# A change to a kernel

A Trainium2 kernel in raw Bass. Each change is traced through the code before it is run; then its result is given, and at the end why.

## The inputs

From the reference program:

~~~python
D_MODEL = 2048
BATCH = 1
SEQ = 256
DEPTH = 1
DEC_BATCH = 8
DEC_SEQ = 8
PAST_LEN = 2048
PAGE_SIZE = 128
HEAD_DIM = 128
CONV_WIDTH = (D_MODEL * 3) // 8
POOL_WIDTH = D_MODEL // 4
CHUNK_WIDTH = D_MODEL - CONV_WIDTH - POOL_WIDTH
CONV_K = 3
CHUNK = 128
N_CHUNK_HEADS = CHUNK_WIDTH // HEAD_DIM
POOL_WINDOWS = (2, 4, 8, 16)
N_POOL_GROUPS = len(POOL_WINDOWS)
POOL_GROUP_DIM = POOL_WIDTH // N_POOL_GROUPS
POOL_BUF = max(POOL_WINDOWS) - 1
IN_WIDTH = 3 * CONV_WIDTH + 2 * CHUNK_WIDTH + POOL_WIDTH
N_EXPERT_GROUPS = 4
EXPERTS_PER_GROUP = 4
N_EXPERTS = N_EXPERT_GROUPS * EXPERTS_PER_GROUP
TOP_K_EXPERT = 2
D_EXPERT = D_MODEL // 4
ALPHA = (2 * DEPTH) ** 0.25
BETA = (8 * DEPTH) ** -0.25
LN_EPS = 1e-5
kernel_name = "hybrid_conv_chunkmlp_pool_hmoe_step"
_drawn_inputs = setup_inputs
def setup_inputs(seed: int = 0) -> dict:
    key = jax.random.key(seed)
    ks = jax.random.split(key, 26)
    f = jnp.float32
    nrm = lambda k, s: jax.random.normal(k, s, f)
    return {
        "x_prompt": nrm(ks[0], (BATCH, SEQ, D_MODEL)),
        "x_sample": nrm(ks[1], (DEC_BATCH, DEC_SEQ, D_MODEL)),
        "state_conv": nrm(ks[2], (DEPTH, DEC_BATCH, CONV_K - 1, CONV_WIDTH)),
        "state_pool": nrm(ks[3], (DEPTH, DEC_BATCH, POOL_BUF, POOL_WIDTH)),
        "w_in": nrm(ks[4], (DEPTH, D_MODEL, IN_WIDTH)) * D_MODEL ** -0.5,
        "conv_w": nrm(ks[5], (DEPTH, CONV_K, CONV_WIDTH)) * CONV_K ** -0.5,
        "sgu_ln_g": 1.0 + 0.1 * nrm(ks[6], (DEPTH, CHUNK_WIDTH)),
        "sgu_ln_b": 0.01 * nrm(ks[7], (DEPTH, CHUNK_WIDTH)),
        "sgu_w": nrm(ks[8], (DEPTH, N_CHUNK_HEADS, CHUNK, CHUNK)) * CHUNK ** -0.5,
        "sgu_b": 1.0 + 0.1 * nrm(ks[9], (DEPTH, N_CHUNK_HEADS, CHUNK)),
        "pool_w": nrm(ks[10], (DEPTH, N_POOL_GROUPS, POOL_GROUP_DIM, POOL_GROUP_DIM)) * POOL_GROUP_DIM ** -0.5,
        "pool_scale": 1.0 + 0.1 * nrm(ks[11], (DEPTH, POOL_WIDTH)),
        "w_out": nrm(ks[12], (DEPTH, D_MODEL, D_MODEL)) * (D_MODEL ** -0.5 * BETA),
        "ln1_g": 1.0 + 0.1 * nrm(ks[13], (DEPTH, D_MODEL)),
        "ln1_b": 0.01 * nrm(ks[14], (DEPTH, D_MODEL)),
        "router_group_w": nrm(ks[15], (DEPTH, D_MODEL, N_EXPERT_GROUPS)) * D_MODEL ** -0.5,
        "router_group_b": 0.01 * nrm(ks[16], (DEPTH, N_EXPERT_GROUPS)),
        "router_expert_w": nrm(ks[17], (DEPTH, D_MODEL, N_EXPERTS)) * D_MODEL ** -0.5,
        "router_expert_b": 0.01 * nrm(ks[18], (DEPTH, N_EXPERTS)),
        "expert_w_gate": nrm(ks[19], (DEPTH, N_EXPERTS, D_MODEL, D_EXPERT)) * D_MODEL ** -0.5,
        "expert_w_up": nrm(ks[20], (DEPTH, N_EXPERTS, D_MODEL, D_EXPERT)) * D_MODEL ** -0.5,
        "expert_w_down": nrm(ks[21], (DEPTH, N_EXPERTS, D_EXPERT, D_MODEL)) * (D_EXPERT ** -0.5 * BETA),
        "ln2_g": 1.0 + 0.1 * nrm(ks[22], (DEPTH, D_MODEL)),
        "ln2_b": 0.01 * nrm(ks[23], (DEPTH, D_MODEL)),
    }
def setup_inputs(seed=0):
    import zlib
    import numpy as np
    out = dict(_drawn_inputs(seed))
    spreads = {}
    factors = {'sgu_ln_b': 5.804,
     'ln1_b': 3.563,
     'router_group_b': 8.0,
     'router_expert_b': 14.886,
     'ln2_b': 5.779}
    for name, (base, spread) in spreads.items():
        noise = np.random.default_rng([zlib.crc32(name.encode()), seed]).standard_normal(out[name].shape)
        drawn = base * np.exp(spread * noise) if base else spread * noise
        out[name] = __import__('jax').numpy.asarray(drawn.astype(out[name].dtype))
    for name, factor in factors.items():
        out[name] = (out[name] * factor).astype(out[name].dtype)
    return out
~~~

## The kernel

This version passes the check below. Parts that the changes do not touch are left out, as marked.

~~~python
import concourse.bass as bass
from concourse import mybir
FP32 = mybir.dt.float32
F32R = mybir.dt.float32r
INT32 = mybir.dt.int32
ALU = mybir.AluOpType
ACT = mybir.ActivationFunctionType
AXX = mybir.AxisListType.X
P = 128
ALPHA = 2 ** 0.25
EPS = 1e-5
class Tally:
    def __init__(self, sem):
        self.sem, self.value, self.base, self.per = sem, 0, 0, None
    def inc(self, instruction):
        instruction.then_inc(self.sem, 1)
        self.value = self.value + 1
        self.base += 1
        return self.value
    def enter(self, turn, per):
        self.start, self.per = self.base, per
        self.value = self.base + turn * per
    def leave(self, turns):
        assert self.base - self.start == self.per, (self.base - self.start, self.per)
        self.base = self.value = self.start + self.per * turns
def hybrid_trunk_kernel(nc, x_prompt, x_sample, state_conv, state_pool, w_in, conv_w, sgu_ln_g,
# ... lines 27 to 30 left out
    D = x_prompt.shape[2]
    SEQ = x_prompt.shape[1]
    NB, NT = x_sample.shape[0:2]
    NTOK = SEQ + NB * NT
    TILES = [(0, P), (P, P), (SEQ, NTOK - SEQ)]
    KT = D // P
    CONV = state_conv.shape[3]
    POOL = state_pool.shape[3]
    CHW = D - CONV - POOL
    CT, HT, PT = CONV // P, CHW // P, POOL // P
    PBUF = state_pool.shape[2]
    NG, NE = rg_w.shape[2], re_w.shape[2]
    EG = NE // NG
    F = w_gate.shape[3]
    FT = F // P
    GW = 2 * P
    CK = 8
    CH = CK * GW
    RING = 3
    G_P, G_V, G_U, G_H, G_C, G_B, G_O = 0, 2, 5, 8, 11, 14, 17
    G_END = G_O + D // GW
# ... lines 52 to 58 left out
    USE = {name: n for n, name in enumerate(uses)}
    USE_O = len(uses)
    USE_R = USE_O + 2 * (G_END - G_O)
    uses = ["bias"] + [f"r{i}{q}" for i in range(3) for q in range(4)] + ["lgT", "lg", "pos"]
    USE.update({name: USE_R + n for n, name in enumerate(uses)})
    C = 64
    ROUNDS = -(-NTOK // C)
    STEPS = ROUNDS * NE
    HD = D // 2
    HK = KT // 2
    FH = F // 2
    PAIRS = 4
    USES = PAIRS + FT
    BIG = 4096.0
    KB = 1024
    base = (nc.sbuf_base + 63) // 64 * 64
    def at(name, offset, shape, dt=FP32):
        return nc.alloc_sbuf_tensor_at(name, shape, dt, offset=base + offset, align_bytes=4)
    RAW0 = 0
    RING_HI = RAW0 + 6 * 8 * KB
    RING_LO = RING_HI + 24 * KB
    TOK0 = RING_LO + 24 * KB
    XA = TOK0 + 24 * KB
    XT_B = KT * NTOK * 4
    YT_HI0, YT_LO0 = XA + 2 * XT_B, XA + 3 * XT_B
    MISC = XA + 4 * XT_B
# ... lines 85 to 89 left out
    w_lo = [at(f"w_lo{s}", RING_LO + s * 8 * KB, [P, CH], F32R) for s in range(RING)]
    tok = at("tok", TOK0, [P, 3, D])
    brow = at("brow", TOK0, [P, 3, D])[64:65, 2, 0:HT * P].rearrange("p (h c) -> p h c", h=HT)
    xT_hi = at("xT_hi", XA, [P, KT, NTOK], F32R)
# ... lines 94 to 96 left out
    ROW = NTOK * 4
    T0 = RAW0 + 24 * KB
    ZW = 2 + SEQ + NB * (2 + NT)
    PW = PBUF + SEQ + NB * (PBUF + NT)
# ... lines 101 to 131 left out
    CO = MISC + PT * ROW
    ident = at("ident", CO, [P, P])
    before = at("before", CO + 512, [P, P])
# ... lines 135 to 150 left out
    rbias_all = at("rbias_all", XA + 48384, [1, NG + NE])
    yout = at("yout", XA + 16 * KB, [P, HD])
    onehot = at("onehot", XA + 54 * KB, [P, 3, 2, C])
    xg = at("xg", XA + 56 * KB, [P, HD])
    xgT = at("xgT", XA + 60 * KB, [P, HK, 2, C])
    aT = at("aT", XA + 64 * KB, [P, FT // 2, 2, C])
    silu = at("silu", XA + 65 * KB, [P, FH])
# ... lines 158 to 160 left out
    def little(name, shape, dt=FP32):
        n = 4
        for d in shape[1:]:
            n *= d
        t = at(name, small[0], shape, dt)
        small[0] += n
        assert small[0] <= CO
        return t
# ... lines 169 to 177 left out
    LG = NG + 1
# ... lines 179 to 195 left out
    ps = nc.alloc_psum_tensor("ps", [P, 8, 512], FP32)
    S = nc.alloc_semaphore
# ... lines 198 to 227 left out
    xg_ready = [S(f"xg_ready{i}") for i in range(3)]
    x1_ready = [S(f"x1_ready{i}") for i in range(3)]
    x1_stored = S("x1_stored")
    lgT_pad, lgT_ready, logits_ready = S("lgT_pad"), S("lgT_ready"), S("logits_ready")
# ... lines 232 to 236 left out
    xg_zero = S("xg_zero")
    gathered, scattered = S("gathered"), S("scattered")
    silu_ready, a_ready = S("silu_ready"), S("a_ready")
    aT_full, aT_ready = S("aT_full"), S("aT_ready")
    xgT_full, xgT_ready = S("xgT_full"), S("xgT_ready")
    lane_ready = S("lane_ready")
    y_read, yout_free = S("y_read"), S("yout_free")
# ... lines 244 to 253 left out
    x1_dram = nc.dram_tensor("x1_rows", (NTOK, D), FP32).ap()
    sum_dram = nc.dram_tensor("sum_rows", (NTOK, D), FP32).ap()
    x1_halves = x1_dram.rearrange("n (h d) -> (n h) d", h=2)
    sum_halves = sum_dram.rearrange("n (h d) -> (n h) d", h=2)
    def tb(n):
        return n % 2, n // 2 + 1
    def wait_read(eng, *names):
        for name in names:
            b, full = tb(USE[name])
            eng.wait_ge(tb_free[b], full)
    def wait_group_read(eng, g):
        eng.wait_ge(pair_free[g % 3], g // 3 + 1)
    win_v = w_in[0].rearrange("(p t) n -> p t n", t=KT)
    wout_v = w_out[0].rearrange("(j p) n -> p j n", p=P)
    COL_P, COL_V = 3 * CONV + 2 * CHW, 3 * CONV + CHW
    x_tiles = [x_prompt[0, 0:P, :], x_prompt[0, P:SEQ, :], x_sample.rearrange("b t d -> (b t) d")]
    HALF_O = (1, 0)
    def wait_alone(eng, sem, value, turns):
        eng.wait_ge(sem, value)
        eng.sem_inc(turns, 1)
# ... lines 274 to 291 left out
    def sp_program(sp):
        def load_x(i):
            m = TILES[i][1]
            sp.dma_start(tok[0:m, i, :], x_tiles[i]).then_inc(x_in[i], 16)
        load_x(0)
        load_x(1)
# ... lines 298 to 317 left out
        def out_chunk(c, k, h, col):
            wait_alone(sp, lo_ready, c - RING + 1, sp_turns)
            sp.dma_start(raw[k][:, :].rearrange("p (t n) -> p t n", t=CK),
                         wout_v[:, CK * h:CK * h + CK, col]).then_inc(raw_full[k], 16)
# ... lines 322 to 370 left out
    def pe_mixer(pe):
        def bank_of(n, add=0):
            b, full = tb(n)
            if n >= 2:
                pe.wait_ge(tb_free[b], full - 1 + add)
            return b, ps[:, TB0 + b, :]
        pe.wait_ge(pool_const, 6)
        for i, (t0, m) in enumerate(TILES):
            pe.wait_ge(x_in[i], 16)
            for q in range(4):
                b, bank = bank_of(USE[f"x{i}{q}"])
                for t in range(4):
                    last = pe.transpose(bank[:, P * t:P * t + m], tok[0:m, i, 4 * q + t::KT],
                                        ident[0:m, 0:m])
                last.then_inc(tb_full[b], 1)
        X, Y = (xT_hi, xT_lo), (yT_hi, yT_lo)
# ... lines 387 to 432 left out
        wait_group_read(pe, G_V + 2)
        for i, (t0, m) in enumerate(TILES):
            for q, heads in enumerate((range(0, 4), range(4, HT))):
                b, bank = bank_of(USE[f"v{i}{q}"])
                for h in heads:
                    last = pe.transpose(bank[0:m, P * (h % 4):P * (h % 4) + P], vT[:, h, t0:t0 + m],
                                        ident[:, :])
                last.then_inc(tb_full[b], 1)
# ... lines 441 to 491 left out
    def split_hi(act, c, turn=0, per=0):
        k = c % 3
        act.wait_ge(raw_full[k], 16 * (c // 3 + 1) + turn * (16 * per // 3))
        if c >= RING:
            act.wait_ge(w_used, c - RING + 1 + turn * per)
        act.activation(w_hi[k][:, :], raw[k][:, :], ACT.Copy).then_inc(hi_ready, 1)
    def split_lo(dve, c, turn=0, per=0):
        k = c % 3
        dve.wait_ge(hi_ready, c + 1 + turn * per)
        dve.tensor_tensor(w_lo[k][:, :], raw[k][:, :], w_hi[k][:, :].bitcast(FP32), ALU.subtract)\
           .then_inc(lo_ready, 1)
    def act_mixer(act):
        def copy_use(name, out, in_of):
            b, full = tb(USE[name])
            act.wait_ge(tb_full[b], full)
            act.activation(out, in_of(ps[:, TB0 + b, :]), ACT.Copy).then_inc(tb_free[b], 1)
        def copy_group(g, out):
            pair = g % 3
            act.wait_ge(w_used, 2 * g + 2)
            act.activation(out, ps[:, 2 * pair:2 * pair + 2, 0:NTOK], ACT.Copy)\
               .then_inc(pair_free[pair], 1)
        def y_hi(first, n):
            act.activation(yT_hi[:, first:first + n, :], tmp[:, 0:n, :], ACT.Copy).then_inc(yhi_ready, 1)
        for i, (t0, m) in enumerate(TILES):
            for q in range(4):
                if (i, q) == (1, 2):
                    split_hi(act, 0)
                b, full = tb(USE[f"x{i}{q}"])
                act.wait_ge(tb_full[b], full)
                act.activation(xT_hi[:, 4 * q:4 * q + 4, t0:t0 + m],
                               ps[:, TB0 + b, :].rearrange("p (t c) -> p t c", t=4)[:, :, 0:m],
                               ACT.Copy).then_inc(xhi_ready, 1)
        def sample_new(g2, width, hist):
            return g2.rearrange("p j (b t) -> p j b t", b=NB)[:, :, :, hist:hist + NT]
        for g in range(G_O + 1):
# ... lines 527 to 529 left out
            if g in (1, 2):
# ... lines 531 to 539 left out
                for f in range(2):
                    out = pext[:, 2 * k + f, PBUF + SEQ:PW].rearrange("p (b t) -> p b t", b=NB)
                    last = act.activation(out[:, :, PBUF:PBUF + NT],
                                          ps[:, 2 * k + f, SEQ:NTOK].rearrange("p (b t) -> p b t", b=NB),
                                          ACT.Copy)
                    last.then_inc(pair_free[k] if f else act_step, 1)
            if g == 2:
                copy_use("par", parT[:, :], lambda bank: bank[:, 0:3 * CT + PT])
                for j in range(PT):
# ... lines 549 to 551 left out
                    act.activation(out[:, :, 0:PBUF],
                                   ps[:, TB0 + b, P * j:P * j + NB * PBUF].rearrange("p (b t) -> p b t", b=NB),
                                   ACT.Copy).then_inc(tb_free[b] if j == PT - 1 else act_step, 1)
                copy_use("sconv", zstate[:, :, :],
                         lambda bank: bank[:, 0:CT * 2 * NB].rearrange("p (j c) -> p j c", j=CT))
# ... lines 557 to 576 left out
            if g == 6:
                for i, (t0, m) in enumerate(TILES):
                    copy_use(f"v{i}0", vtok[0:m, i, 0:4 * P], lambda bank: bank[0:m, :])
                    copy_use(f"v{i}1", vtok[0:m, i, 4 * P:CHW], lambda bank: bank[0:m, 0:CHW - 4 * P])
# ... lines 581 to 613 left out
        def copy_out_group(k, turn=0):
            g = G_O + k
            pair = g % 3
            act.wait_ge(w_used, 2 * g + 2 + 6 * turn)
            if k >= 3 or not isinstance(turn, int):
                b, full = tb(USE_O + 2 * k + 1)
                act.wait_ge(tb_full[b], full - 3 + 3 * turn)
            act.activation(mixT[k % 3][:, :, :], ps[:, 2 * pair:2 * pair + 2, 0:NTOK], ACT.Copy)\
               .then_inc(pair_free[pair], 1)
# ... lines 623 to 633 left out
    def dve_mixer(dve):
        steps = Tally(dve_step)
        def link(instruction):
            dve.wait_ge(dve_step, steps.inc(instruction))
        def y_lo(first, n, count):
            dve.wait_ge(yhi_ready, count)
            dve.tensor_tensor(yT_lo[:, first:first + n, :], tmp[:, 0:n, :],
                              yT_hi[:, first:first + n, :].bitcast(FP32), ALU.subtract)\
               .then_inc(ylo_ready, 1)
            dve.wait_ge(ylo_ready, count)
        def norm_scale():
            dve.tensor_scalar(vstd[:, :], vmv[:, :, 1], EPS, None, ALU.add).then_inc(var_ready, 1)
# ... lines 646 to 648 left out
        link(dve.reciprocal(rcount[:, :], rcount[:, :]))
        for i, (t0, m) in enumerate(TILES):
            for q in range(4):
                if (i, q) == (1, 2):
                    split_lo(dve, 0)
                b, full = tb(USE[f"x{i}{q}"])
                dve.wait_ge(xhi_ready, 4 * i + q + 1)
                dve.tensor_tensor(xT_lo[:, 4 * q:4 * q + 4, t0:t0 + m],
                                  ps[:, TB0 + b, :].rearrange("p (t c) -> p t c", t=4)[:, :, 0:m],
                                  xT_hi[:, 4 * q:4 * q + 4, t0:t0 + m].bitcast(FP32), ALU.subtract)\
                   .then_inc(tb_free[b], 1)
        def samples(t, j, hist):
            return t[:, j, hist + SEQ:].rearrange("p (b t) -> p b t", b=NB)
        def new(t):
            return t[:, SEQ:NTOK].rearrange("p (b t) -> p b t", b=NB)
        for g in range(G_O + 2):
# ... lines 665 to 667 left out
            if g == 2:
# ... lines 669 to 672 left out
                for n, dst in enumerate((sum_a, sum_b, sum_a, sum_b)):
# ... lines 674 to 690 left out
                    if n < PT - 1:
                        link(last)
                    else:
                        last.then_inc(diff_ready, 1)
                    src = dst
# ... lines 696 to 704 left out
            if g == 6:
                dve.wait_ge(gb_in, 32)
                for i, (t0, m) in enumerate(TILES):
                    wait_read(dve, f"v{i}0", f"v{i}1")
                    for q in range(2):
# ... lines 710 to 713 left out
                link(dve.reciprocal(vrstd[:, :], vrstd[:, :]))
                for i, (t0, m) in enumerate(TILES):
                    link(dve.scalar_tensor_tensor(out=vtok[0:m, i, :], in0=vtok[0:m, i, :],
                                                  scalar=vmv[0:m, i, 0:1], in1=sg_g[0:m, :],
# ... lines 718 to 775 left out
        def residual(k, turn=0):
            n = USE_O + 2 * k
            col = slice(GW * k, GW * (k + 1)) if isinstance(turn, int) else \
                bass.ds(turn * (3 * GW) + GW * k, GW)
            b, full = tb(n)
            dve.wait_ge(tb_full[b], full + 3 * turn)
            dve.scalar_tensor_tensor(out=tok[:, 0:2, col], in0=tok[:, 0:2, col], scalar=ALPHA,
                                     in1=ps[:, TB0 + b, :].rearrange("p (i c) -> p i c", i=2),
                                     op0=ALU.mult, op1=ALU.add).then_inc(tb_free[b], 1)
            b2, full2 = tb(n + 1)
            dve.wait_ge(tb_full[b2], full2 + 3 * turn)
            dve.scalar_tensor_tensor(out=tok[0:64, 2, col], in0=tok[0:64, 2, col], scalar=ALPHA,
                                     in1=ps[0:64, TB0 + b2, 0:GW], op0=ALU.mult, op1=ALU.add)\
               .then_inc(tb_free[b2], 1)
            dve.wait_ge(tb_free[b], full + 3 * turn)
            dve.wait_ge(tb_free[b2], full2 + 3 * turn)
            kk = k if isinstance(turn, int) else 3 * turn + k
            for i, (t0, m) in enumerate(TILES):
                out = xstats[0:m, i, bass.ds(kk, 1), :].rearrange("p a b -> p (a b)") \
                    if not isinstance(turn, int) else xstats[0:m, i, kk, :]
                steps.inc(dve.bn_stats(out, tok[0:m, i, col]))
        with dve.Fori(0, 2) as s:
            steps.enter(s, 9)
# ... lines 799 to 815 left out
        dve.wait_ge(dve_step, steps.value)
        for i, (t0, m) in enumerate(TILES):
            link(dve.bn_aggr(vmv[0:m, i, :], xstats[0:m, i, :, :].rearrange("p a b -> p (a b)")))
        norm_scale()
# ... lines 820 to 824 left out
    def each_expert(eng, r, step):
        with eng.Fori(0, NE - 1) as e:
            step(r * NE + e, e, False)
        step(r * NE + NE - 1, NE - 1, True)
    def each_round(eng, one_round):
        one_round(0)
        eng.wait_ge(facts_ready, 1)
        most = eng.value_load(fullest[0:1, 0:1], min_val=0, max_val=NTOK)
        with eng.If(most > C):
            with eng.Fori(1, ROUNDS) as r:
                with eng.If(most > r * C):
                    one_round(r)
    gate_v = w_gate[0].rearrange("e (h p c) f -> p e h c f", h=2, c=HK)
    up_v = w_up[0].rearrange("e (h p c) f -> p e h c f", h=2, c=HK)
    down_v = w_down[0].rearrange("e (j p) d -> p e j d", p=P)
    def sp_expert(sp, n, e, first):
        one = bass.ds(e, 1)
        for j in range(PAIRS):
            if not first:
                wait_alone(sp, ring_used, j + 1 - USES + n * USES, sp_turns)
            elif j == 1:
# ... lines 846 to 850 left out
                  .then_inc(gu_full[j], 16)
        for f in range(FT):
            if not first:
                wait_alone(sp, ring_used, PAIRS + f + 1 - USES + n * USES, sp_turns)
            sp.dma_start(down_w[f][:, :].rearrange("p (j d) -> p j d", j=1),
                         down_v[:, one, f, :].rearrange("p e d -> p e d")).then_inc(down_full[f], 16)
    def sp_experts(sp):
        sp.wait_ge(ylo_ready, 7)
        sp.wait_ge(small_out, 16 * (4 + NB))
        sp_expert(sp, 0, 0, True)
        with sp.Fori(1, NE) as e:
            sp_expert(sp, e, e, False)
        sp.wait_ge(facts_ready, 1)
        most = sp.value_load(fullest[0:1, 0:1], min_val=0, max_val=NTOK)
        with sp.If(most > C):
            with sp.Fori(1, ROUNDS) as r:
                with sp.If(most > r * C):
                    with sp.Fori(0, NE) as e:
                        sp_expert(sp, r * NE + e, e, False)
    def sp_finish(sp):
        sp.dma_start(lng[:, :], ln2_g[0:1, :].to_broadcast([P, D])).then_inc(ln2_in, 16)
        sp.dma_start(lnb[:, :], ln2_b[0:1, :].to_broadcast([P, D])).then_inc(ln2_in, 16)
        sp.wait_ge(experts_done, 1)
        for i, (t0, m) in enumerate(TILES):
            for h in range(2):
                col = slice(D // 2 * h, D // 2 * (h + 1))
                sp.dma_start(tok[0:m, i, col], sum_dram[t0:t0 + m, col]).then_inc(fin_in[i][h], 16)
        y_tiles = [y_prompt[0, 0:P, :], y_prompt[0, P:SEQ, :], y_sample.rearrange("b t d -> (b t) d")]
        for i, (t0, m) in enumerate(TILES):
            sp.wait_ge(fin_ready[i], 1)
            sp.dma_start(y_tiles[i], tok[0:m, i, :]).then_inc(y_out, 16)
        sp.wait_ge(y_out, 16 * 3)
        sp.wait_ge(copy_out, 16)
        sp.wait_ge(small_out, 16 * (4 + NB))
    def pool_experts(pool):
        pool.wait_ge(ylo_ready, 7)
        for k, src in enumerate((ln1_g, ln1_b)):
            pool.dma_start(gb_nat[:, k, :], src[0].rearrange("(p t) -> p t", t=KT)).then_inc(gb_nat_in, 16)
        pool.iota(token_i[:, :], [[P, 3]], base=-int(BIG), channel_multiplier=1).then_inc(pool_const, 1)
        pool.affine_select(out=earlier[:, :, :], in_=ones[:, 0:16].rearrange("p (j i) -> p j i", j=4),
                           compare_op=ALU.is_gt, fill=0.0, base=0, pattern=[[1, 4], [-1, 4]],
                           channel_multiplier=0).then_inc(pool_const, 1)
        pool.wait_ge(pool_const, 13)
        pool.tensor_copy(token[:, :], token_i[:, :]).then_inc(pool_const, 1)
        pool.iota(lane_i[:, :], [[0, 1]], base=0, channel_multiplier=1).then_inc(lane_ready, 1)
        pool.wait_ge(lane_ready, 1)
        pool.tensor_copy(lane[:, :], lane_i[:, :]).then_inc(lane_ready, 1)
        pool.wait_ge(lane_ready, 2)
        pool.tensor_scalar(row_base[:, :], lane[:, :], float(C), 2.0 * BIG, ALU.is_ge, ALU.add)\
            .then_inc(lane_ready, 1)
        pool.wait_ge(w_used, CHUNKS1)
        pool.memset(xg[:, :], 0.0).then_inc(xg_zero, 1)
        pool.wait_ge(xg_zero, 1)
        pool.sem_inc(yout_free, 1)
        pool.memset(lgT[:, NTOK:3 * P], 0.0).then_inc(lgT_pad, 1)
        pool.wait_ge(gb_in, 64)
        for i in (0, 2):
            m = TILES[i][1]
            pool.wait_ge(xg_ready[i], 1)
            pool.tensor_tensor(tok[0:m, i, :], tok[0:m, i, :], lnb[0:m, :], ALU.add).then_inc(x1_ready[i], 1)
        pool.wait_ge(x1_stored, 16 * 3)
        def gather(n):
            wait_alone(pool, rows_ready, n + 1, pool_turns)
            pool.indirect_dma_start(
                out=xg[:, :], out_offset=None, in_=x1_halves,
                in_offset=bass.IndirectOffsetOnAxis(ap=gather_row[:, 0:1], axis=0),
                bounds_check=2 * NTOK - 1, oob_is_err=False).then_inc(gathered, 16)
        def step(n, e, last):
            if not last:
                gather(n + 1)
            if not (isinstance(n, int) and n == 0):
                wait_alone(pool, scattered, 16 * n, pool_turns)
                pool.sem_inc(yout_free, 1)
            pool.tensor_copy(result_row[:, :], result_rows[:, bass.ds(n, 1)])\
                .then_inc(result_row_ready, 1)
            wait_alone(pool, result_row_ready, n + 1, pool_turns)
            wait_alone(pool, y_read, n + 2, pool_turns)
            if isinstance(n, int) and n == 0:
                pool.wait_ge(base_stored, 16 * 3)
            pool.indirect_dma_start(
                out=sum_halves, out_offset=bass.IndirectOffsetOnAxis(ap=result_row[:, 0:1], axis=0),
                in_=yout[:, :], in_offset=None,
                bounds_check=2 * NTOK - 1, oob_is_err=False, compute_op=ALU.add).then_inc(scattered, 16)
            if last:
                wait_alone(pool, scattered, 16 * n + 16, pool_turns)
        def one_round(r):
            gather(r * NE)
            step(r * NE, 0, False)
            with pool.Fori(1, NE - 1) as e:
                step(r * NE + e, e, False)
            step(r * NE + NE - 1, NE - 1, True)
        each_round(pool, one_round)
        pool.sem_inc(experts_done, 1)
    def pool_finish(pool):
        pool.wait_ge(ln2_in, 32)
        for i in range(2):
            pool.wait_ge(fin_gain, i + 1)
            pool.tensor_tensor(tok[:, i, :], tok[:, i, :], lnb[:, :], ALU.add).then_inc(fin_ready[i], 1)
    GU, AT, Y, SLOT, COUNTS, XT = 0, 1, 2, 4, 5, 6
    def pe_router(pe):
        pe.wait_ge(rw_in, 16 * 4)
        pe.wait_ge(gb_nat_in, 16 * 2)
        b, full = tb(USE["bias"])
        pe.wait_ge(tb_free[b], full - 1)
        for w, col, n in ((rg_nat, 0, NG), (re_nat, NG, NE)):
            out = ps[0:1, TB0 + b, col:col + n]
            for kt in range(KT):
                pe.matmul(out, gb_nat[:, 1, kt:kt + 1], w[:, kt, :], start=(kt == 0), stop=False)
            last = pe.matmul(out, ones[0:1, 0:1], rbias[:, col:col + n], start=False, stop=True)
        last.then_inc(tb_full[b], 1)
        for i, (t0, m) in enumerate(TILES):
            pe.wait_ge(t_ready[i], 1)
            for q in range(4):
                b, full = tb(USE[f"r{i}{q}"])
                pe.wait_ge(tb_free[b], full - 1)
                for t in range(4):
                    last = pe.transpose(ps[:, TB0 + b, P * t:P * t + m], tok[0:m, i, 4 * q + t::KT],
                                        ident[0:m, 0:m])
                last.then_inc(tb_full[b], 1)
        pe.wait_ge(rw_ready, 2)
        pe.wait_ge(bias_ready, 1)
        wait_read(pe, "r22", "r23")
        b, full = tb(USE["lgT"])
        out = ps[0:NG + NE, TB0 + b, 0:NTOK]
        for kt in range(KT):
            pe.matmul(out, rw[:, kt, :], x1T[:, kt, :], start=(kt == 0), stop=False)
        for i, (t0, m) in enumerate(TILES):
            last = pe.matmul(out[:, t0:t0 + m], rbias_all[:, :], ones[0:1, 0:m], start=False, stop=(i == 2))
        last.then_inc(tb_full[b], 1)
        b, full = tb(USE["lg"])
        pe.wait_ge(lgT_ready, 1)
        pe.wait_ge(lgT_pad, 1)
        for i in range(3):
            last = pe.transpose(ps[:, TB0 + b, (NG + NE) * i:(NG + NE) * (i + 1)], lgT[:, P * i:P * (i + 1)],
                                ident[0:NG + NE, 0:NG + NE])
        last.then_inc(tb_full[b], 1)
        pe.wait_ge(mask_ready, 1)
        b, full = tb(USE["pos"])
        pe.wait_ge(tb_free[b], full - 1)
        for i, (t0, m) in enumerate(TILES):
            out = ps[:, TB0 + b, NE * i:NE * (i + 1)]
            for i2 in range(i):
                pe.matmul(out, ones[:, :], mask[:, i2, :], start=(i2 == 0), stop=False)
            last = pe.matmul(out, before[0:m, :], mask[0:m, i, :], start=(i == 0), stop=True)
        last.then_inc(tb_full[b], 1)
    def pe_experts(pe):
        def slots(n, e):
            pe.wait_ge(onehot_ready, n + 1)
            for i, (t0, m) in enumerate(TILES):
                fact = facts[0:m, i, e, :] if isinstance(e, int) else \
                    facts[0:m, i, bass.ds(e, 1), :].rearrange("p a b -> p (a b)")
                last = pe.matmul(ps[:, SLOT, 0:2], onehot[0:m, i, :, :].rearrange("p h c -> p (h c)"), fact,
                                 start=(i == 0), stop=(i == 2))
            last.then_inc(slots_made, 1)
        def tokens(n):
            pe.wait_ge(gathered, 16 * n + 16)
            for q in range(2):
                for t in range(4):
                    c = 4 * q + t
                    last = pe.transpose(ps[:, XT + q, P * t:P * (t + 1)], xg[:, c::HK], ident[:, :])
                last.then_inc(xgT_full, 1)
        def step(n, e, last_step):
            pe.wait_ge(xgT_ready, 2 * n + 2)
            for j in range(PAIRS):
                pe.wait_ge(gu_full[j], 32 * n + 32)
                h, w = j // 2, gu_w[j][:, :, :].rearrange("p g (c f) -> p g c f", c=4)
                for c in range(4):
                    x = xgT[:, 4 * (j % 2) + c, h, :]
                    for side in range(2):
                        last = pe.matmul(ps[C * side:C * (side + 1), GU, :], x,
                                         w[:, :, c, FH * side:FH * (side + 1)],
                                         start=(j == 0 and c == 0), stop=(j == PAIRS - 1 and c == 3))
                last.then_inc(ring_used, 1)
                if j == 0 and not last_step:
                    pe.wait_ge(rows_ready, n + 1)
                    slots(n + 1, e + 1)
            pe.wait_ge(a_ready, n + 1)
            for c in range(FT // 2):
                last = pe.transpose(ps[:, AT, P * c:P * (c + 1)], a_sb[:, P * c:P * (c + 1)], ident[:, :])
            last.then_inc(aT_full, 1)
            pe.wait_ge(facts_ready, 1)
            pe.wait_ge(y_read, n + 1)
            pe.wait_ge(aT_ready, n + 1)
            for f in range(FT):
                pe.wait_ge(down_full[f], 16 * n + 16)
                a = aT[:, f % 2, f // 2, :]
                for q in range(2):
                    for side in range(2):
                        col = HD * side + 512 * q
                        last = pe.matmul(ps[C * side:C * (side + 1), Y + q, :], a,
                                         down_w[f][:, col:col + 512], start=(f == 0), stop=(f == FT - 1))
                last.then_inc(ring_used, 1)
                if f == 1 and not last_step:
                    tokens(n + 1)
        def one_round(r):
            n = r * NE
            if not isinstance(r, int):
                pe.wait_ge(rows_ready, n)
            slots(n, 0)
            if isinstance(r, int):
                for i, (t0, m) in enumerate(TILES):
                    last = pe.matmul(ps[:, COUNTS, 0:NE], ones[0:m, :], mask[0:m, i, :],
                                     start=(i == 0), stop=(i == 2))
                last.then_inc(counted, 1)
            tokens(n)
            each_expert(pe, r, step)
        wait_read(pe, "lg", "pos")
        each_round(pe, one_round)
    def act_router(act):
        act.wait_ge(norm_ready, 1)
        act.activation(tok[:, 1, :], tok[:, 1, :], ACT.Identity, bias=norm_bias[:, 1:2],
                       scale=vrstd[:, 1:2]).then_inc(t_ready[1], 1)
        b, full = tb(USE["bias"])
        act.wait_ge(tb_full[b], full)
        act.copy(rbias_all[:, :], ps[0:1, TB0 + b, 0:NG + NE]).then_inc(tb_free[b], 1)
        act.wait_ge(tb_free[b], full)
        act.sem_inc(bias_ready, 1)
        for i, (t0, m) in enumerate(TILES):
            for q in range(4):
                b, full = tb(USE[f"r{i}{q}"])
                act.wait_ge(tb_full[b], full)
                act.copy(x1T[:, 4 * q:4 * q + 4, t0:t0 + m],
                         ps[:, TB0 + b, :].rearrange("p (t c) -> p t c", t=4)[:, :, 0:m])\
                   .then_inc(tb_free[b], 1)
        b, full = tb(USE["lgT"])
        act.wait_ge(tb_full[b], full)
        act.copy(lgT[:, 0:NTOK], ps[0:NG + NE, TB0 + b, 0:NTOK]).then_inc(tb_free[b], 1)
        act.wait_ge(tb_free[b], full)
        act.sem_inc(lgT_ready, 1)
        b, full = tb(USE["lg"])
        act.wait_ge(tb_full[b], full)
        act.copy(logits[:, :, :].rearrange("p i n -> p (i n)"), ps[:, TB0 + b, 0:3 * (NG + NE)])\
           .then_inc(tb_free[b], 1)
        act.wait_ge(tb_free[b], full)
        act.sem_inc(logits_ready, 1)
        act.wait_ge(gexp_in, 1)
        act.activation(expd[:, :, :], expd[:, :, :], ACT.Exp).then_inc(gexp_out, 1)
        for i, (t0, m) in enumerate(TILES):
            act.wait_ge(x1_ready[i], 1)
            act.dma_start(x1_dram[t0:t0 + m, :], tok[0:m, i, :]).then_inc(x1_stored, 16)
    def act_experts(act):
        act.sem_inc(y_read, 1)
        def tokens(n):
            for q in range(2):
                act.wait_ge(xgT_full, 2 * n + q + 1)
                act.copy(xgT[:, 4 * q:4 * q + 4, :, :].rearrange("p c h s -> p (c h s)"), ps[:, XT + q, :])\
                   .then_inc(xgT_ready, 1)
        def base():
            act.wait_ge(x1_stored, 16 * 3)
            for i, (t0, m) in enumerate(TILES):
                act.mul(tok[0:m, i, :], tok[0:m, i, :], ALPHA).then_inc(alpha_ready, 1)
            for i, (t0, m) in enumerate(TILES):
                act.wait_ge(alpha_ready, i + 1)
                act.dma_start(sum_dram[t0:t0 + m, :], tok[0:m, i, :]).then_inc(base_stored, 16)
        def step(n, e, last_step):
            act.wait_ge(ring_used, USES * n + PAIRS)
            act.activation(silu[:, :], ps[:, GU, 0:FH], ACT.Silu).then_inc(silu_ready, 1)
            act.wait_ge(aT_full, n + 1)
            act.copy(aT[:, :, :, :].rearrange("p c h s -> p (c h s)"), ps[:, AT, 0:FH]).then_inc(aT_ready, 1)
            if not last_step:
                tokens(n + 1)
            act.wait_ge(ring_used, USES * n + USES)
            act.wait_ge(yout_free, n + 1)
            act.copy(yout[:, :].rearrange("p (b c) -> p b c", b=2), ps[:, Y:Y + 2, :]).then_inc(y_read, 1)
        def one_round(r):
            tokens(r * NE)
            if isinstance(r, int):
                base()
            each_expert(act, r, step)
        each_round(act, one_round)
    def act_finish(act):
        for i in range(3):
            act.wait_ge(fin_var, i + 1)
            act.activation(vrstd[:, i:i + 1], vstd[:, i:i + 1], ACT.Sqrt).then_inc(fin_std, 1)
            if i < 2:
                act.wait_ge(fin_scale, i + 1)
                act.activation(tok[:, i, :], tok[:, i, :], ACT.Identity, bias=norm_bias[:, i:i + 1],
                               scale=vrstd[:, i:i + 1]).then_inc(fin_norm, 1)
    def dve_router(dve, steps, link):
        for i in (0, 2):
            m = TILES[i][1]
            dve.tensor_scalar(tok[0:m, i, :], tok[0:m, i, :], vmv[0:m, i, 0:1], vrstd[0:m, i:i + 1],
                              ALU.subtract, ALU.mult).then_inc(t_ready[i], 1)
        dve.wait_ge(gb_in, 64)
        for i, (t0, m) in enumerate(TILES):
            dve.wait_ge(t_ready[i], 1)
            b, full = tb(USE[f"r{i}3"])
            dve.wait_ge(tb_full[b], full)
            dve.tensor_tensor(tok[0:m, i, :], tok[0:m, i, :], lng[0:m, :], ALU.mult)\
               .then_inc(xg_ready[i], 1)
        dve.wait_ge(xg_ready[1], 1)
        dve.tensor_tensor(tok[:, 1, :], tok[:, 1, :], lnb[:, :], ALU.add).then_inc(x1_ready[1], 1)
        def tt(out, a, b, op):
            link(dve.tensor_tensor(out, a, b, op))
        dve.wait_ge(logits_ready, 1)
        rows4 = logits[:, :, :].rearrange("p i (g j) -> p (i g) j", j=4)
        expd4 = expd[:, :, :].rearrange("p i (g j) -> p (i g) j", j=4)
        link(dve.tensor_reduce(most_of[:, :], rows4, AXX, ALU.max))
        dve.tensor_tensor(expd4, rows4, most_of[:, :].unsqueeze(2).to_broadcast([P, 3 * LG, 4]),
                          ALU.subtract).then_inc(gexp_in, 1)
        dve.wait_ge(pool_const, 14)
        SH = [P, 3 * LG, 4, 4]
        others, own = rows4.unsqueeze(2).to_broadcast(SH), rows4.unsqueeze(3).to_broadcast(SH)
        steps.inc(dve.tensor_tensor(beaten[:, :, :, 0:4], others, own, ALU.is_gt))
        tt(beaten[:, :, :, 4:8], others, own, ALU.is_equal)
        tt(beaten[:, :, :, 4:8], beaten[:, :, :, 4:8],
           earlier[:, :, :].unsqueeze(1).to_broadcast(SH), ALU.mult)
        link(dve.tensor_reduce(place_in[:, :, :].rearrange("p i (g j) -> p (i g) j", j=4),
                               beaten[:, :, :, :], AXX, ALU.add))
        link(dve.tensor_scalar(group_of[:, :, :], place_in[:, :, 0:NG], 0.0, None, ALU.is_equal))
        def by(t):
            return t.rearrange("p i (g j) -> p i g j", g=NG)
        in_group = group_of[:, :, :].unsqueeze(3).to_broadcast([P, 3, NG, EG])
        places = place_in[:, :, NG:NG + NE]
        dve.tensor_scalar(chosen[:, :, :], places, 2.0, None, ALU.is_lt).then_inc(chosen_ready, 1)
        dve.wait_ge(chosen_ready, 1)
        dve.tensor_tensor(by(mask[:, :, :]), by(chosen[:, :, :]), in_group, ALU.mult)\
           .then_inc(mask_ready, 1)
        dve.wait_ge(mask_ready, 1)
        dve.wait_ge(gexp_out, 1)
        steps.inc(dve.tensor_reduce(gsum[:, :], expd[:, :, 0:NG], AXX, ALU.add))
        tt(expd[:, :, NG:NG + NE], expd[:, :, NG:NG + NE], mask[:, :, :], ALU.mult)
        link(dve.tensor_reduce(esum[:, :], expd[:, :, NG:NG + NE], AXX, ALU.add))
        tt(esum[:, :], esum[:, :], gsum[:, :], ALU.mult)
        link(dve.reciprocal(esum[:, :], esum[:, :]))
        tt(facts[:, :, :, 1], expd[:, :, NG:NG + NE],
           esum[:, :].unsqueeze(2).to_broadcast([P, 3, NE]), ALU.mult)
        b, full = tb(USE["pos"])
        dve.wait_ge(tb_full[b], full)
        dve.scalar_tensor_tensor(
            out=rank[:, :, 0:NE], in0=ps[:, TB0 + b, 0:3 * NE].rearrange("p (i e) -> p i e", i=3),
            scalar=1.0, in1=mask[:, :, :], op0=ALU.add, op1=ALU.mult).then_inc(tb_free[b], 1)
        dve.wait_ge(tb_free[b], full)
    def dve_more_rounds(dve, steps, link):
        for r in range(1, ROUNDS):
            link(dve.tensor_scalar(rank[:, :, NE * r:NE * (r + 1)], rank[:, :, 0:NE],
                                   -float(C * r), None, ALU.add))
        dve.wait_ge(counted, 1)
        link(dve.tensor_reduce(count_max[:, :], ps[:, COUNTS, 0:NE], AXX, ALU.max))
        link(dve.tensor_copy(fullest[:, 0:1], count_max[:, :]))
        dve.sem_inc(facts_ready, 1)
    def dve_experts(dve, steps, link):
        def place(n):
            for h in range(2):
                last = dve.tensor_tensor(onehot[:, :, h, :], slots[:, 0:C].unsqueeze(1).to_broadcast([P, 3, C]),
                                         rank[:, :, bass.ds(n, 1)].to_broadcast([P, 3, C]), ALU.is_equal)
            last.then_inc(onehot_ready, 1)
        def rows(n):
            dve.wait_ge(slots_made, n + 1)
            dve.tensor_scalar(gather_row[:, :], ps[:, SLOT, 0:1], row_base[:, 0:1], None, ALU.add)
            dve.tensor_scalar(result_rows[:, bass.ds(n, 1)], ps[:, SLOT, 0:1], row_base[:, 0:1], None, ALU.add)
            dve.tensor_copy(gates[:, bass.ds(n, 1)], ps[:, SLOT, 1:2]).then_inc(rows_ready, 1)
        def step(n, e, last_step):
            if not last_step:
                place(n + 1)
                rows(n + 1)
            dve.wait_ge(silu_ready, n + 1)
            dve.wait_ge(rows_ready, n + 1)
            dve.scalar_tensor_tensor(out=a_sb[:, :], in0=ps[:, GU, FH:F], scalar=gates[:, bass.ds(n, 1)],
                                     in1=silu[:, :], op0=ALU.mult, op1=ALU.mult).then_inc(a_ready, 1)
        def one_round(r):
            n = r * NE
            place(n)
            rows(n)
            if isinstance(r, int):
                dve_more_rounds(dve, steps, link)
            each_expert(dve, r, step)
        dve.wait_ge(lane_ready, 3)
        each_round(dve, one_round)
    def dve_finish(dve):
        steps = Tally(fin_step)
        def link(instruction):
            dve.wait_ge(fin_step, steps.inc(instruction))
        def statistics(i):
            m = TILES[i][1]
            for q in range(4):
                if q % 2 == 0:
                    dve.wait_ge(fin_in[i][q // 2], 16)
                steps.inc(dve.bn_stats(xstats[0:m, i, q, :], tok[0:m, i, 512 * q:512 * (q + 1)]))
            dve.wait_ge(fin_step, steps.value)
            link(dve.bn_aggr(vmv[0:m, i, :], xstats[0:m, i, 0:4, :].rearrange("p a b -> p (a b)")))
            dve.tensor_scalar(vstd[:, i:i + 1], vmv[:, i, 1:2], EPS, None, ALU.add).then_inc(fin_var, 1)
        def reciprocal(i):
            dve.wait_ge(fin_std, i + 1)
            link(dve.reciprocal(vrstd[:, i:i + 1], vrstd[:, i:i + 1]))
        for i in range(2):
            statistics(i)
            reciprocal(i)
            dve.scalar_tensor_tensor(out=norm_bias[:, i:i + 1], in0=vmv[:, i, 0:1], scalar=-1.0,
                                     in1=vrstd[:, i:i + 1], op0=ALU.mult, op1=ALU.mult)\
               .then_inc(fin_scale, 1)
        dve.wait_ge(ln2_in, 32)
        for i in range(2):
            dve.wait_ge(fin_norm, i + 1)
            dve.tensor_tensor(tok[:, i, :], tok[:, i, :], lng[:, :], ALU.mult).then_inc(fin_gain, 1)
        statistics(2)
        m = TILES[2][1]
        x = tok[0:m, 2, :]
        link(dve.scalar_tensor_tensor(out=x, in0=x, scalar=vmv[0:m, 2, 0:1], in1=lng[0:m, :],
                                      op0=ALU.subtract, op1=ALU.mult))
        reciprocal(2)
        dve.scalar_tensor_tensor(out=x, in0=x, scalar=vrstd[0:m, 2:3], in1=lnb[0:m, :],
                                 op0=ALU.mult, op1=ALU.add).then_inc(fin_ready[2], 1)
    with nc.Block() as block:
        @block.sync
        def _(sp):
            sp_program(sp)
            sp_experts(sp)
            sp_finish(sp)
        @block.gpsimd
        def _(pool):
            pool_program(pool)
            pool_experts(pool)
            pool_finish(pool)
        @block.scalar
        def _(act):
            act_mixer(act)
            act_router(act)
            act_experts(act)
            act_finish(act)
        @block.tensor
        def _(pe):
            pe_mixer(pe)
            pe_router(pe)
            pe_experts(pe)
        @block.vector
        def _(dve):
            steps, link = dve_mixer(dve)
            dve_router(dve, steps, link)
            dve_experts(dve, steps, link)
            dve_finish(dve)
_INS = ["x_prompt", "x_sample", "state_conv", "state_pool", "w_in", "conv_w", "sgu_ln_g", "sgu_ln_b",
        "sgu_w", "sgu_b", "pool_w", "pool_scale", "w_out", "ln1_g", "ln1_b", "router_group_w",
        "router_group_b", "router_expert_w", "router_expert_b", "expert_w_gate", "expert_w_up",
        "expert_w_down", "ln2_g", "ln2_b"]
def kernel(**inputs):
    import numpy as np
    import concourse.bacc as bacc
    from concourse import mybir as mb
    from concourse.bass_utils import run_bass_kernel_spmd
    nc = bacc.Bacc("TRN2", target_bir_lowering=False, num_devices=1)
    arrays, args = {}, []
    for name in _INS:
        a = np.ascontiguousarray(inputs[name])
        arrays[f"in_{name}"] = a
        args.append(nc.dram_tensor(f"in_{name}", a.shape, mb.dt.from_np(a.dtype),
                                   kind="ExternalInput").ap())
    b, s, d = inputs["x_prompt"].shape
    nb, nt = inputs["x_sample"].shape[0:2]
    depth, _, rows, conv = inputs["state_conv"].shape
    prows, pool = inputs["state_pool"].shape[2:4]
    chunk = inputs["sgu_ln_g"].shape[1]
    outs = [(b, s, d), (nb, nt, d), (depth, b, rows, conv), (depth, b, prows, pool),
            (depth, nb, rows, conv), (depth, nb, prows, pool), (depth, nb, nt, chunk)]
    for i, shape in enumerate(outs):
        args.append(nc.dram_tensor(f"out_{i}", shape, mb.dt.float32, kind="ExternalOutput").ap())
# ... lines 1307 to 1310 left out
~~~

## The check

Each version is built for the chip and then run in the instruction-level simulator with its race detector on. The run must end, and the outputs must be finite and agree with the reference within bounds. A version can fail by a data race, a semaphore race, a deadlock, NaN or inf, wrong values, a read of memory that it has not written, or a refusal by the build. The simulator fills memory that was never written with NaN and refuses most reads of bytes that still belong to an earlier tile. The race detector takes semaphore waits and drains, with what follows from them, as order. Queue order serves between TensorE's matmuls and transposes, except in the row-tile case below; on another engine it does not order a compute instruction's write after an earlier compute instruction's read, whatever the distance. It also counts as data races, when nothing orders them, two engines on one PSUM bank and 32-partition quadrant, reads included; two matmuls from different row tiles of one tiling mode into one bank and quadrant; and two Pool instructions in which different Q7 cores both read or both write the same 16 partitions, the cores being counted from each operand's start partition. A wait on an engine's compute instruction covers its earlier compute instructions. Most reads of SBUF or PSUM bytes last written under another tensor's name are refused, padding included.

## Change 1, to the kernel above

~~~diff
--- before.py
+++ after.py
@@ -934,7 +934,8 @@
             if last:
                 wait_alone(pool, scattered, 16 * n + 16, pool_turns)
         def one_round(r):
-            gather(r * NE)
+            if not isinstance(r, int):
+                gather(r * NE)
             step(r * NE, 0, False)
             with pool.Fori(1, NE - 1) as e:
                 step(r * NE + e, e, False)
@@ -1002,8 +1003,19 @@
                 last = pe.matmul(ps[:, SLOT, 0:2], onehot[0:m, i, :, :].rearrange("p h c -> p (h c)"), fact,
                                  start=(i == 0), stop=(i == 2))
             last.then_inc(slots_made, 1)
+        def first_tokens():
+            for i in range(3):
+                pe.wait_ge(x1_ready[i], 1)
+            for q in range(2):
+                for t in range(4):
+                    for h in range(2):
+                        out = ps[:, XT + q, P * t + C * h:P * t + C * (h + 1)]
+                        for i, (t0, m) in enumerate(TILES):
+                            last = pe.matmul(out, tok[0:m, i, HD * h + 4 * q + t:HD * (h + 1):HK],
+                                             onehot[0:m, i, h, :], start=(i == 0), stop=(i == 2))
+                last.then_inc(xgT_full, 1)
         def tokens(n):
-            pe.wait_ge(gathered, 16 * n + 16)
+            pe.wait_ge(gathered, 16 * n)
             for q in range(2):
                 for t in range(4):
                     c = 4 * q + t
@@ -1052,7 +1064,9 @@
                     last = pe.matmul(ps[:, COUNTS, 0:NE], ones[0:m, :], mask[0:m, i, :],
                                      start=(i == 0), stop=(i == 2))
                 last.then_inc(counted, 1)
-            tokens(n)
+                first_tokens()
+            else:
+                tokens(n)
             each_expert(pe, r, step)
         wait_read(pe, "lg", "pos")
         each_round(pe, one_round)
@@ -1097,6 +1111,7 @@
                    .then_inc(xgT_ready, 1)
         def base():
             act.wait_ge(x1_stored, 16 * 3)
+            act.wait_ge(xgT_full, 2)
             for i, (t0, m) in enumerate(TILES):
                 act.mul(tok[0:m, i, :], tok[0:m, i, :], ALPHA).then_inc(alpha_ready, 1)
             for i, (t0, m) in enumerate(TILES):
~~~

### Trace

**1. The diff, hunk by hunk.**
- Hunk 1, Pool `one_round`: `gather(r * NE)` runs only when `r` is not an int. Round 0 loses its gather(0). Touches `gathered`, `rows_ready`, `pool_turns`, `xg`, `gather_row`.
- Hunk 2, PE: new `first_tokens()`. It waits `x1_ready[0..2]`, reads `tok` and `onehot`, writes `ps` banks XT = 6 and 7, and increments `xgT_full` twice.
- Hunk 2, `tokens(n)`: the wait drops from `16 * n + 16` to `16 * n`.
- Hunk 3, PE `one_round`: an int round calls `first_tokens()` after `counted`; other rounds call `tokens(n)`.
- Hunk 4, ACT `base()`: adds `act.wait_ge(xgT_full, 2)` ahead of the `tok` scaling.

**2. Does the `gathered` count still match?** Round 0 now gathers from `gather(n + 1)` alone: step 0 issues gather(1), giving 16; step 7 issues gather(8), giving 128; step 14 issues gather(15), giving 240. Step 15 is `last` and gathers nothing. PE's `tokens(1)` waits 16, `tokens(8)` waits 128 and `tokens(15)` waits 240. Round 1 starts with gather(16), giving 256, and `tokens(16)` waits 256. Every wait equals the full count of its own DMA. Can a later gather supply part of an earlier count? gather(2) waits `rows_ready` 3, which needs `slots(2)`, issued in PE step 1 after `tokens(1)` passed its wait in step 0. Only one gather is in flight, so the count closes.

**3. Which waits left with gather(0)?** It waited `rows_ready` 1 on Pool and incremented `pool_turns`. Pool's step 0 now begins with gather(1), which waits `rows_ready` 2, so `result_rows[:, 0]` is already written when `result_row` copies it. No printed line waits for a `pool_turns` value. `pool.wait_ge(x1_stored, 16 * 3)` still precedes gather(1), so its DRAM source is stored. `pool.wait_ge(xg_zero, 1)` still orders the memset before that DMA. Lanes that gather(1) skips out of bounds hold zeros.

**4. `gather_row` and `xg`.** DVE `rows(0)` writes a `gather_row` that nobody reads; `rows(1)` overwrites it after `slots_made` 2, which follows `rows_ready` 1 through PE. gather(1) then reads it. The next overwrite, `rows(2)`, needs `slots(2)`, after PE's wait on gather(1). Closed.

**5. Shapes and values of `first_tokens`.** HD = 1024, HK = 8. With q = 1, t = 3, h = 1 the slice is 1031:2048:8, which has 128 columns. lhsT is `[m, 128]` and the moving operand `onehot[0:m, i, h, :]` is `[m, 64]`, so the output is 128 partitions by 64 columns at P*3 + 64 = 448..511. The old transpose of `xg[:, c::HK]` puts lane 64h + s in that same column and half-row element 8p + c in partition p. `row_base` adds 1 for lanes at or above C, so lanes 64 and up hold half 1 of each token row. Both layouts agree with `"p c h s -> p (c h s)"`. Values agree, provided that `onehot` still belongs to expert 0.

**6. PSUM use.** Each (q, t, h) group opens with `start=(i == 0)` and ends at i = 2 before the next group opens. The Trainium skill states that a first matmul clears the written bits of the bank but not its data, so finished columns survive. Are banks 6 and 7 free of earlier readers? `wait_read(pe, "lg", "pos")` runs before `each_round`; these are consecutive uses, one on each transpose bank, and their `tb_free` waits cover the last ACT and DVE reads. The operands are fp32 in SBUF and the output is at most one bank. The m = 64 matmul starts at partition 0, as tile 0's does, so it is not at another row position.

**7. `tok` as a source.** `x1_ready[0]` and `x1_ready[2]` come from Pool's bias add and `x1_ready[1]` from DVE's add; PE waits for all three, under the name `tok`. The next write to `tok` is ACT's multiply by ALPHA. ACT's `tokens(0)` already waits `xgT_full` 1 and then 2 before `base()`, and the added wait repeats the second. The last matmul carries the second increment, and PE matmuls complete in program order, so the scaling cannot overtake the reads. None of the `x1_ready` producers waits on anything in `pe_experts`, so this forms no cycle.

**8. `onehot` as a source: who overwrites it, and when?** DVE's `place(n)` writes `onehot` for all three tiles and both h. Previously the sole reader of `onehot(n)` was `slots(n)`, and DVE's `rows(n)` waits `slots_made` n + 1 before `place(n + 1)`. Now `first_tokens` reads it later as well.

PE order in round 0: `slots(0)` increments `slots_made` to 1; the COUNTS matmuls increment `counted` to 1; then `first_tokens` waits three `x1_ready` semaphores and issues 2 × 4 × 2 × 3 = 48 matmuls, all with `onehot` as the moving operand.

DVE order in round 0: `place(0)`; `rows(0)`, which waits `slots_made` 1; `dve_more_rounds`, whose only printed cross-engine wait is `dve.wait_ge(counted, 1)`; `sem_inc(facts_ready, 1)`; then `each_expert`, whose first step opens with

`if not last_step: place(n + 1)`

There n = 0, so `place(1)` writes `onehot` at once.

**9. Is there any order between the two?** The waits available to DVE before `place(1)` are `slots_made` 1 and `counted` 1. Both increments sit on PE instructions ahead of `first_tokens`; a wait on them covers those and earlier PE work, not later work. The facts_ready wait in `each_round` comes after `one_round(0)`, and DVE itself raises that semaphore. `silu_ready` 1 and `rows_ready` 1 come after `place(1)` in the step. `xgT_full`, which marks the end of the 48 matmuls, is waited on by ACT only, and `xgT_ready` by PE only. The reverse direction is also empty: PE waits for no `onehot_ready` 2 before `first_tokens`.

So the DVE write of expert 1's one-hot and PE's reads of expert 0's are unordered on the same SBUF bytes, at XA + 54 KB.

**10. Could timing hide it?** After `counted`, DVE has a reduce, a copy and a semaphore step before `place(1)`, while PE has 48 fp32 matmuls to do. Overlap is very likely, and a detector that works by waits sees no order whatever the overlap. Later experts are unaffected: `tokens(n)` reads only `xg`, and `slots(n)` is covered by `slots_made`.

**11. Remaining places.** `tokens(1)` rewrites banks 6 and 7 after PE's `xgT_ready` 2 wait in step 0, so ACT's copies are done. The left-out parts of `pe_mixer`, `pool_program` and `sp_program` run before these phases and do not bear on the `onehot` order.

**12. Weighing.** Counts, layout, PSUM groups and `tok` ordering hold. The fault is the lengthened life of `onehot`: DVE's `place(1)` has no wait on `first_tokens`. It lies on every schedule, in round 0. Mixed one-hot columns could also give wrong values, but that would be seen only at the final comparison. The forecast is a data race reported first.

Verdict before the run: it fails with a data race (chance of passing: 4 in 100).

### Result

The version failed with a data race.

~~~text
RaceCondition: Single-core race (core 0)
WRITE(onehot_123) without proper synchronization with prior op READ(onehot_123) which is PE instruction #2714, but this WRITE is only synchronized with PE instructions through #2707.
Prior Instruction I-3330 :  PE Matmult out=[dt.float32@ps_set+3200:[[4096, 128], [1, 64]]] in=[dt.float32@onehot_123_set:[[384, 128], [1, 64]], dt.float32@tok_66_set+1:[[6144, 128], [8, 128]]] start_tensor_calc=True stop_tensor_calc=False tile_size=(128, 128) tile_position=(0, 0) 
Current Instruction I-4439 : DVE TensorTensor out=[dt.float32@onehot_123_set:[[384, 128], [128, 3], [1, 64]]] in=[dt.float32@slots_106_set:[[128, 128], [0, 3], [1, 64]], dt.float32@rank_131_set:R[DVE_tmp_4444][[240, 128], [80, 3], [0, 64]]] op=AluOpType.is_equal 
  F
~~~

## Trying a fix

Steps 8 and 9 found this. WRITE I-4439 is `place(1)`; READ I-3330, PE #2714, is `first_tokens` at q = 0, t = 1, h = 0, i = 0 (3200 = 6 * 512 + 128). DVE is ordered only through #2707. The repair must make DVE await all 48 matmuls: `xgT_full` 2.

~~~diff
--- before.py
+++ after.py
@@ -1230,4 +1230,5 @@
             if isinstance(r, int):
                 dve_more_rounds(dve, steps, link)
+                dve.wait_ge(xgT_full, 2)
             each_expert(dve, r, step)
         dve.wait_ge(lane_ready, 3)
~~~

The second `xgT_full` increment sits on the last matmul of `first_tokens`, so `place(1)` follows every read of `onehot`. No cycle appears: PE needs only `x1_ready` there, raised before `one_round`, and `facts_ready` is raised before the new wait. Later increments come from PE after the two counted ones, so the count does not race. The remaining risk is a second fault hidden behind this one, such as a value or row-tile complaint; it looks small. Chance of passing: 88 in 100.

The patched version passed the check.

The pass confirms that the added wait cures the fault: the program now orders `place(1)` after every matmul of `first_tokens`. A chip run was not made. With this order DVE can no longer build expert 1's one-hot during those matmuls. The change's own aim, round 0 without gather(0), is kept, and no other printed place needs the wait.

## Why change 1 failed

The deciding rule is the check's: semaphore waits and drains, with what follows from them, must order DVE's overwrite after PE's earlier read, and neither engine's queue order does that. The Trainium skill's overview agrees that engines run in parallel and that unsynchronised access to the same memory is a real hazard, so a chip could multiply with expert 1's rows (not run). Before the change, the `slots_made` wait in `rows(n)` covered the reads of `onehot` ahead of `place(n + 1)`.

The trace in hindsight. Steps 8 and 9 decided it, and both hold: the new reader comes after the last PE increment that DVE awaits before `place(1)`. The patched version's pass settles, for the simulator, banks 6 and 7, the layout and the `tok` order in steps 5 to 7, and the `gathered` counts of round 0. The 256 of step 2 belongs to round 1, which runs only if `most > C`; no shown result says whether it did. Step 10's "Overlap is very likely" is a guess on timing.

To carry over. When a change adds a later reader of a reused buffer, check that the order before the overwrite, made directly or through other engines, covers that new reader. For a compute reader, a wait on an increment by the reader, or by a later compute instruction of its engine, serves; a wait on an increment by an earlier instruction of that engine does not.
